# A change to a kernel

A Trainium2 kernel in raw Bass. Each change is traced through the code before it is run; then its result is given, and at the end why.

## The inputs

From the reference program:

~~~python
D_MODEL = 2048
BATCH = 1
SEQ = 256
DEPTH = 1
DEC_BATCH = 8
DEC_SEQ = 4
PAST_LEN = 2048
PAGE_SIZE = 128
D_A = D_MODEL
H_A = 8
DH_A = D_A // H_A
D_B = D_MODEL
G_B = 8
CHUNK = 128
CONV_W = 4
EPS = 1e-6
COLUMN_SPLITS = (("q", D_A), ("k", D_A), ("v", D_A), ("o", D_A), ("za", D_A),
                 ("ig", H_A), ("fg", H_A),
                 ("u", D_B), ("vb", D_B), ("zb", D_B),
                 ("ga", D_MODEL), ("gb", D_MODEL))
kernel_name = "hybrid_mlstm_gmlp_gated_decode_step"
_drawn_inputs = setup_inputs
def setup_inputs(seed: int = 0) -> dict:
    key = jax.random.key(seed)
    ks = jax.random.split(key, 24)
    f32 = jnp.float32
    nrm = lambda k, s, sc: (jax.random.normal(k, s, f32) * sc)
    n_cols = _n_cols()
    return {
        "x_prompt": nrm(ks[0], (BATCH, SEQ, D_MODEL), 1.0),
        "x_sample": nrm(ks[1], (DEC_BATCH, DEC_SEQ, D_MODEL), 1.0),
        "state_mlstm_C": nrm(ks[2], (DEC_BATCH, H_A, DH_A, DH_A), DH_A ** -0.5),
        "state_mlstm_n": nrm(ks[3], (DEC_BATCH, H_A, DH_A), DH_A ** -0.5),
        "state_mlstm_m": nrm(ks[4], (DEC_BATCH, H_A), 1.0),
        "state_conv_qk": nrm(ks[5], (DEC_BATCH, CONV_W - 1, 2 * D_A), 1.0),
        "g_pre": 1.0 + nrm(ks[6], (D_MODEL,), 0.05),
        "w_in": nrm(ks[7], (D_MODEL, n_cols), D_MODEL ** -0.5),
        "b_ig": nrm(ks[8], (H_A,), 0.1),
        "b_fg": jnp.linspace(3.0, 6.0, H_A, dtype=f32) + nrm(ks[9], (H_A,), 0.1),
        "w_conv": nrm(ks[10], (CONV_W, 2 * D_A), CONV_W ** -0.5),
        "b_conv": nrm(ks[11], (2 * D_A,), 0.02),
        "g_head": 1.0 + nrm(ks[12], (H_A, DH_A), 0.05),
        "ln_g": 1.0 + nrm(ks[13], (D_B,), 0.05),
        "ln_b": nrm(ks[14], (D_B,), 0.02),
        "w_s": nrm(ks[15], (G_B, CHUNK, CHUNK), 0.5 * CHUNK ** -0.5),
        "b_s": 1.0 + nrm(ks[16], (G_B, CHUNK), 0.1),
        "w_pa": nrm(ks[17], (D_A, D_MODEL), D_A ** -0.5),
        "w_pb": nrm(ks[18], (D_B, D_MODEL), D_B ** -0.5),
        "w_out": nrm(ks[19], (D_MODEL, D_MODEL), D_MODEL ** -0.5),
        "g_post": 1.0 + nrm(ks[20], (D_MODEL,), 0.05),
    }
def setup_inputs(seed=0):
    import zlib
    import numpy as np
    out = dict(_drawn_inputs(seed))
    spreads = {}
    factors = {'g_head': 3.454, 'ln_b': 2.792}
    for name, (base, spread) in spreads.items():
        noise = np.random.default_rng([zlib.crc32(name.encode()), seed]).standard_normal(out[name].shape)
        drawn = base * np.exp(spread * noise) if base else spread * noise
        out[name] = __import__('jax').numpy.asarray(drawn.astype(out[name].dtype))
    for name, factor in factors.items():
        out[name] = (out[name] * factor).astype(out[name].dtype)
    return out
~~~

## The kernel

This version passes the check below. Parts that the changes do not touch are left out, as marked.

~~~python
import concourse.bass as bass
from concourse import mybir
F32 = mybir.dt.float32
F32R = mybir.dt.float32r
ALU = mybir.AluOpType
ACT = mybir.ActivationFunctionType
ds = bass.ds
P = 128
D = 2048
KT = D // P
HEADS, DH = 8, 256
GROUPS = 8
TP, NB, TS = 256, 8, 4
S = NB * TS
T = TP + S
PW = 256
# ... lines 17 to 20 left out
XPS = HIST + TP
XPW = XPS + NB * (HIST + TS)
CW = XPW - HIST
HALVES = (slice(0, D // 2), slice(D // 2, D))
QUARTERS = tuple(slice(c, c + D // 4) for c in range(0, D, D // 4))
Y_PARTS = ([(P, 0, slice(c, c + D // 4)) for c in (0, D // 4)] + [(P, 0, slice(D // 2, D))]
# ... lines 27 to 32 stand in the diff
COL_Q, COL_K, COL_V, COL_O, COL_ZA = (D * i for i in range(5))
COL_IG = 5 * D
COL_U = COL_IG + 2 * HEADS
COL_VB, COL_ZB, COL_GA, COL_GB = (COL_U + D * i for i in range(1, 5))
V0, G0, MB0, H0, MA0, O0 = 0, 8, 24, 40, 80, 96
V_USE, G_USE, MB_USE, H_USE, MA_USE, O_USE = (0, 0), (4, 4), (12, 12), (20, 20), (44, 36), (52, 44)
PAIRS = 104
class Steps:
    def __init__(self, eng, sem, before=0):
        self.eng, self.sem, self.before, self.n = eng, sem, before, 0
    def __call__(self, ins):
        self.n += 1
        ins.then_inc(self.sem, 1)
        self.eng.wait_ge(self.sem, self.before + self.n)
def build(nc, x_prompt, x_sample, state_C, state_n, state_m, state_conv, g_pre, w_in, b_ig, b_fg,
# ... lines 48 to 51 left out
    class Area:
        def __init__(self, start):
            self.at = start
        def __call__(self, name, shape, dt=F32):
            n = 4
            for s in shape[1:]:
                n *= s
            t = nc.alloc_sbuf_tensor_at(name, shape, dt, offset=self.at)
            self.at += (n + 31) // 32 * 32
            assert self.at <= limit, (name, self.at, limit)
            return t
    fixed = Area(base)
    xh = fixed("xh", [P, KT, T], F32R)
    xl = fixed("xl", [P, KT, T], F32R)
    raw = fixed("raw", [P, CHUNKS, CK, PW])
# ... lines 67 to 83 left out
    nT = fixed("nT", [P, 2, NB * HEADS, 2], F32R)
# ... lines 85 to 89 left out
    phase = y_.at
# ... lines 91 to 116 left out
    ypost_end = b.at
    g = Area(yarea)
# ... lines 119 to 136 left out
    gqs = g("gqs", [96, T])
    gqs4 = g("gqs4", [96, P])
    gdx = g("gdx", [P, HEADS, NB])
    gmn = g("gmn", [HEADS, 1 + NB])
# ... lines 141 to 154 stand in the diff
    kst = a("kst", [P, DH], F32R)
# ... lines 156 to 165 stand in the diff
    vz = a("vz", [P, 2, T])
    og = a("og", [P, 2, T])
    tg = og
# ... lines 169 to 174 stand in the diff
    hst = a("hst", [P, 4, S])
    bcrow = a("bcrow", [P, T + S], F32R)
    ones8h = a("ones8h", [P, P], F32R)
    r3 = a("r3", [P, 3])
    q3 = a("q3", [P, 3])
    f3 = a("f3", [P, 3])
    a = Area(after_part)
# ... lines 182 to 185 left out
    a = Area(phase)
    vf_o = a("vf_o", [P, 2, 2, T])
    assert a.at <= after_part
    a = Area(yarea)
    otok = a("otok", [P, 3, D])
    gpost = a("gpost", [P, D])
    assert a.at <= phase
    xres = Area(base)("xres", [P, 3, D])
    a = Area(phase + 2 * 2 * T * 4)
    osq = a("osq", [P, 3, 8])
    squared = a("squared", [P, 3, PW])
    nout = a("nout", [(NB + 1) * HEADS, DH])
    ps = nc.alloc_psum_tensor("ps", [P, 8, 512], F32)
    def sem(name):
        return nc.alloc_semaphore(name)
    raw_landed = [sem(f"raw_landed{c}") for c in range(CHUNKS)]
    hi_ready, lo_ready, chunk_done = sem("hi_ready"), sem("lo_ready"), sem("chunk_done")
    slot_free = [sem("slot0_free"), sem("slot1_free")]
    x_in, par_in, gin, w_sp_in, ln_in = ([sem(f"x_in{t}") for t in range(3)], sem("par_in"), sem("gin"),
                                         sem("w_sp_in"), sem("ln_in"))
    x_norm_a, x_in_rest, x_sum = sem("x_norm_a"), sem("x_in_rest"), sem("x_sum")
    ws_row, wsb_mm, wsb_set, n_step = sem("ws_row"), sem("wsb_mm"), sem("wsb_set"), sem("n_step")
    n_turn, n_rows, tt_set = sem("n_turn"), sem("n_rows"), sem("tt_set")
    gw_zero, g_in, table_in = sem("gw_zero"), sem("g_in"), sem("table_in")
    consts, const_v, par_t, par_set = sem("consts"), sem("const_v"), sem("par_t"), sem("par_set")
    x_sq, x_var, x_rstd, x_norm, x_t, x_hi, x_lo = (sem(n) for n in (
        "x_sq", "x_var", "x_rstd", "x_norm", "x_t", "x_hi", "x_lo"))
    vf_set, tok_t, tok_ev = sem("vf_set"), sem("tok_t"), sem("tok_ev")
    of_set, otok_t, otok_ev = sem("of_set"), sem("otok_t"), sem("otok_ev")
    gw_hi, gw_lo, g_mm, g_dve, g_act_in, g_act = (sem(n) for n in (
        "gw_hi", "gw_lo", "g_mm", "g_dve", "g_act_in", "g_act"))
    g_rows, g_t, g_set, ws_t, ws_set, v_var, v_rstd, m_out = (sem(n) for n in (
        "g_rows", "g_t", "g_set", "ws_t", "ws_set", "v_var", "v_rstd", "m_out"))
    gb_in, pool_step = sem("gb_in"), sem("pool_step")
    vn_step, vn_ready, sp_mm, sp_used, yg_ready, yg_hi, vr_out, yg_lo = (sem(n) for n in (
        "vn_step", "vn_ready", "sp_mm", "sp_used", "yg_ready", "yg_hi", "vr_out", "yg_lo"))
    ma_sum, ma_hi, ma_lo = sem("ma_sum"), sem("ma_hi"), sem("ma_lo")
    h_const = sem("h_const")
    hst_in, c_in = sem("hst_in"), [sem("c_in0"), sem("c_in1")]
    hist_t, hist_set, bc_row, bc_mm, w_arg, w_exp = (sem(n) for n in (
        "hist_t", "hist_set", "bc_row", "bc_mm", "w_arg", "w_exp"))
    q_ev, k_ev, v_ev, conv_step, silu_q, silu_k, qm_set = (sem(n) for n in (
        "q_ev", "k_ev", "v_ev", "conv_step", "silu_q", "silu_k", "qm_set"))
    ct_t, ct_ev, s_mm, p_set, cn_set, cn_t, cst_ev = (sem(n) for n in (
        "ct_t", "ct_ev", "s_mm", "p_set", "cn_set", "cn_t", "cst_ev"))
    kt_t, kt_ev, kvs_t, kvs_ev, vt_t, vt_ev, num_mm, den_step, r_set, sq_set, var_set, rs_set, f_set = (
        sem(n) for n in ("kt_t", "kt_ev", "kvs_t", "kvs_ev", "vt_t", "vt_ev", "num_mm", "den_step", "r_set",
                         "sq_set", "var_set", "rs_set", "f_set"))
    h_set, ht_t, z_set, gate_set, yf_set, ya_hi, cp_mm, cp_ev, nn_ev, vm_set, cs_mm, cs_ev = (
        sem(n) for n in ("h_set", "ht_t", "z_set", "gate_set", "yf_set", "ya_hi", "cp_mm", "cp_ev",
                         "nn_ev", "vm_set", "cs_mm", "cs_ev"))
# ... lines 237 to 243 stand in the diff
        "x_again", "g_post_in", "o_sq", "osq_set", "o_var", "o_rstd", "y_set", "y_out"))
    def chunked(w):
        return w.rearrange("(c k p) n -> c p k n", k=CK, p=P)
    w_in_v, w_pa_v, w_pb_v, w_out_v = (chunked(w) for w in (w_in, w_pa, w_pb, w_out))
    xp_v = x_prompt.rearrange("o (n p) d -> p (o n) d", p=P)
    xs_v = x_sample.rearrange("b t d -> (b t) d")
    Cs_in = state_C.rearrange("b h (p v) k -> p b h (v k)", p=P)
    Cs_out = C_s.rearrange("b h (p v) k -> p b h (v k)", p=P)
    Cp_out = C_p.rearrange("o h (p v) k -> p (o h) (v k)", p=P)
    conv_in_v = state_conv.rearrange("b r (s n) -> (b r) s n", s=2)
    conv_p_v = conv_p.rearrange("o r (s n) -> (o r) s n", s=2)
    conv_s_v = conv_s.rearrange("b r (s n) -> (b r) s n", s=2)
    block = nc.Block()
    block.__enter__()
# ... lines 258 to 288 stand in the diff
        with sp.Fori(0, GROUPS) as i:
            load_pair(G0 + 2 * i, w_in_v, COL_U + PW * i)
            load_pair(G0 + 1 + 2 * i, w_in_v, COL_ZB + PW * i)
        with sp.Fori(0, 8) as i:
            load_pair(MB0 + 2 * i, w_in_v, COL_GB + PW * i)
# ... lines 294 to 300 stand in the diff
        for i in range(2):
            load_pair(O0 + i, w_out_v, PW * i)
        sp.wait_ge(chunk_done, 4 * O0)
        sp.dma_start(gpost[:], g_post.partition_broadcast(P)).then_inc(g_post_in, 16)
        with sp.Fori(2, 8) as i:
            load_pair(O0 + i, w_out_v, PW * i)
        sp.dma_start(xres[:, 0:2, :], xp_v).then_inc(x_again, 16)
        sp.dma_start(xres[0:S, 2, :], xs_v).then_inc(x_again, 16)
        y_rows = (y_prompt[0, 0:P, :], y_prompt[0, P:TP, :], y_sample.rearrange("b t d -> (b t) d"))
        for k, (n, t, cols) in enumerate(Y_PARTS):
            sp.wait_ge(y_set, k + 1)
            sp.dma_start(y_rows[t][:, cols], otok[0:n, t, cols]).then_inc(y_out, 16)
        sp.wait_ge(y_out, 16 * len(Y_PARTS))
    @block.tensor
    def _(pe):
        def chunk(pair, c, slot, free, mh_, ml_, pieces=None):
            pe.wait_ge(lo_ready, 4 * pair + (c + 1))
            if c == 0 and free is not None:
                pe.wait_ge(slot_free[slot], free)
            for kk in range(CK):
                k = CK * c + kk
                if pieces is not None:
                    pieces(k)
                for j in range(2):
                    out = ps[:, 2 * slot + j, 0:T]
                    cols = slice(P * j, P * j + P)
# ... lines 327 to 331 left out
        def turn(out_bank, src, j):
            for t in range(2):
                pe.transpose(ps[:, out_bank, PW * t + P * j:PW * t + P * j + P],
# ... lines 335 to 369 left out
        def w_s_corners():
            pe.wait_ge(ws_set, 2)
            nc.tensor.matmul(ps[:, 6, 0:S], rep4[:],
                             wsT[:, :, 0:TS], start=True, stop=True).then_inc(ws_t, 1)
# ... lines 374 to 384 left out
        def turn_v(s, pair, reused=True):
            pe.wait_ge(vf_set, pair + 1)
            if reused:
                pe.wait_ge(tok_ev, pair - 1)
# ... lines 389 to 394 left out
        def v_body(i, first=False, second=False):
            for s in range(2):
                for c in range(CHUNKS):
# ... lines 398 to 403 left out
                    if c == 1 and not (first and s == 0):
# ... lines 405 to 408 left out
                        if not (first or second):
                            pe.wait_ge(g_set, 1)
# ... lines 411 to 418 left out
        v_body(0, first=True)
# ... lines 420 to 422 left out
        def g_body(i, first=False):
            for c in range(CHUNKS):
# ... lines 425 to 427 left out
                if c == (3 if first else 2):
# ... lines 429 to 433 left out
                    for j in range(2):
                        cols = slice(P * j, P * j + P)
                        for t in range(2):
                            nc.tensor.matmul(ps[:, 4 + j, P * t:P * t + P], vn[:, t, cols],
                                             wsT[:, ds(i, 1), :].squeeze(1), start=True, stop=True)
                        last = nc.tensor.matmul(ps[:, 4 + j, TP:T], vn[:, 2, cols], wd[:, ds(i, 1), :].squeeze(1),
# ... lines 440 to 443 left out
        g_body(0, first=True)
# ... lines 445 to 453 left out
        def inter(h, b):
            pe.wait_ge(ct_lo, 8 * h + b + 1)
            if b == 0:
                pe.wait_ge(qm_set, h + 1)
            for kh in range(2):
# ... lines 459 to 465 stand in the diff
            pe.wait_ge(vm_set, 8 * h + b + 1)
            if b >= 3:
                pe.wait_ge(cs_ev, 8 * h + b - 2)
            for vh in range(2):
                last = nc.tensor.matmul(ps[:, NEW_BANK[b % 3], DH * vh:DH * vh + DH],
                                        vm[:, b % 4, vh::2], kst[:], start=True, stop=True)
            last.then_inc(cs_mm, 1)
        with pe.Fori(0, HEADS) as h:
            for c in range(CHUNKS):
                chunk(H0 + 5 * h, c, 0, H_USE[0] + 3 * h, xh, xl)
                if c == 2:
                    pe.wait_ge(bc_row, h + 1)
                    pe.wait_ge(hi_ready, 4 * (H0 + 1) + 1 + 20 * h)
                    nc.tensor.matmul(ps[:, X5, 0:T + S], ones8h[:], bcrow[:], start=True, stop=True
                                     ).then_inc(bc_mm, 1)
            for c in range(CHUNKS):
                chunk(H0 + 1 + 5 * h, c, 1, H_USE[1] + 2 * h, xh, xl)
# ... lines 483 to 487 left out
            for c in range(CHUNKS):
                chunk(H0 + 2 + 5 * h, c, 0, H_USE[0] + 1 + 3 * h, xh, xl)
                if c >= 1:
                    inter(h, c - 1)
            for c in range(CHUNKS):
                chunk(H0 + 3 + 5 * h, c, 1, H_USE[1] + 1 + 2 * h, xh, xl)
# ... lines 494 to 571 left out
        def turn_o(s, pair, reused=True):
            pe.wait_ge(of_set, pair + 1)
            if reused:
                pe.wait_ge(otok_ev, pair - 1)
            turn(4 + 2 * s, vf_o[:, s], 0)
            turn(4 + 2 * s, vf_o[:, s], 1).then_inc(otok_t, 1)
        def o_body(i, first=False, second=False):
# ... lines 579 to 592 left out
        o_body(0, first=True)
# ... lines 594 to 598 left out
    def _(act):
        def split_hi(pair, c, first=False):
            act.wait_ge(raw_landed[c], 16 * pair + 16)
            if not first:
                act.wait_ge(chunk_done, 4 * pair - 3 + c)
            nc.scalar.activation(whi[:, c], raw[:, c], ACT.Copy).then_inc(hi_ready, 1)
# ... lines 605 to 621 left out
        split_hi(0, 0, first=True)
# ... lines 623 to 639 left out
        nc.scalar.activation(wg2[:, :, 0:8], wg[:, :, 0:8], ACT.Copy).then_inc(gw_hi, 1)
        nc.scalar.activation(wg2[:, :, 32:40], wg[:, :, 8:16], ACT.Copy).then_inc(gw_hi, 1)
        def v_body(i, first=False, second=False):
            for s in range(2):
                pair = V0 + s + 2 * i
# ... lines 645 to 656 left out
                nc.scalar.activation(vf[:, s], results(s), ACT.Copy).then_inc(vf_set, 1)
                act.wait_ge(vf_set, 2 * i + s + 1)
                act.sem_inc(slot_free[s], 1)
        v_body(0, first=True)
# ... lines 661 to 663 left out
        def g_body(i, first=False):
# ... lines 665 to 668 left out
            nc.scalar.activation(uf[:], results(0), ACT.Copy).then_inc(slot_free[0], 1)
# ... lines 670 to 673 left out
            nc.scalar.activation(yh[:, ds(2 * i, 2), :], yf_g[:], ACT.Copy).then_inc(yg_hi, 1)
        g_body(0, first=True)
# ... lines 676 to 685 left out
        def to_padded(j, slot, done):
            nc.scalar.activation(xp[:, j:j + 2, HIST:XPS], ps[:, 2 * slot:2 * slot + 2, 0:TP],
                                 ACT.Copy).then_inc(done, 1)
            for jj in range(2):
                last = nc.scalar.activation(
                    xp[:, j + jj, XPS:XPW].rearrange("p (b t) -> p b t", t=HIST + TS)[:, :, HIST:],
                    ps[:, 2 * slot + jj, TP:T].rearrange("p (b t) -> p b t", t=TS), ACT.Copy)
                last.then_inc(done, 1)
        def silu(j, done):
            nc.scalar.activation(qk[:, j:j + 2, 0:TP], acc[:, :, 0:TP], ACT.Silu).then_inc(done, 1)
            for jj in range(2):
                nc.scalar.activation(
                    qk[:, j + jj, TP:T].rearrange("p (b t) -> p b t", t=TS),
# ... lines 699 to 709 stand in the diff
                if c == 3:
                    act.wait_ge(w_arg, h + 1)
                    nc.scalar.activation(W[:, 0:416], W[:, 0:416], ACT.Exp).then_inc(w_exp, 1)
            act.wait_ge(h_const, 1)
# ... lines 714 to 716 left out
            for c in range(CHUNKS):
                split_hi(H0 + 2 + 5 * h, c)
                if c == 0:
                    act.wait_ge(wsb_mm, h + 1)
                    nc.scalar.activation(wsb, ps[:, 4, 0:T], ACT.Copy).then_inc(wsb_set, 1)
# ... lines 722 to 727 left out
            for c in range(CHUNKS):
                split_hi(H0 + 3 + 5 * h, c)
# ... lines 730 to 733 left out
            nc.scalar.activation(vz[:], results(0), ACT.Copy).then_inc(v_ev, 1)
            act.wait_ge(v_ev, h + 1)
            act.sem_inc(slot_free[0], 1)
            for c in range(CHUNKS):
                split_hi(H0 + 4 + 5 * h, c)
# ... lines 739 to 745 left out
                if c == 3:
# ... lines 747 to 751 left out
                    nc.scalar.activation(vtok_h[0:S, 2, 0:DH], ps[0:S, 5, DH:2 * DH],
                                         ACT.Copy).then_inc(kvs_ev, 1)
            act.wait_ge(nn_ev, h + 1)
            nc.scalar.activation(og[:], results(1), ACT.Tanh, scale=0.5).then_inc(slot_free[1], 1)
            for c in range(CHUNKS):
                split_hi(H0 + 5 + 5 * h, c)
                if c == 0:
                    act.wait_ge(vt_t, h + 1)
                    nc.scalar.activation(vtok_h[:, 0:2, 0:DH], ps[:, 5, :].rearrange("p (t v) -> p t v", t=2),
                                         ACT.Copy).then_inc(vt_ev, 1)
                    act.wait_ge(inter_mm, 8 * h + 8)
                    nc.scalar.activation(vtok_h[S:2 * S, 2, :], ps[S:2 * S, 4, 0:DH + 2],
                                         ACT.Copy).then_inc(lo_rows, 1)
# ... lines 765 to 781 left out
            nc.scalar.activation(yh[:, ds(2 * h, 2), :], yf[:], ACT.Copy).then_inc(ya_hi, 1)
            act.wait_ge(cp_mm, h + 1)
            nc.scalar.activation(cpo[:], ps[:, 5, :].rearrange("p (v k) -> p v k", v=2),
                                 ACT.Copy).then_inc(cp_ev, 1)
            act.wait_ge(cp_ev, h + 1)
        with act.Fori(0, 8) as i:
# ... lines 788 to 795 left out
            nc.scalar.activation(mh[:, ds(2 * i, 2), :], sm[:], ACT.Copy, scale=0.5).then_inc(ma_hi, 1)
        def squares(s, pair):
            act.wait_ge(otok_t, pair + 1)
# ... lines 799 to 802 left out
        def o_body(i, first=False, second=False, last=False):
            for s in range(2):
# ... lines 805 to 813 left out
                nc.scalar.activation(vf_o[:, s], results(s), ACT.Copy).then_inc(of_set, 1)
# ... lines 815 to 817 left out
        o_body(0, first=True)
        with act.Fori(1, 3) as i:
            o_body(i)
        o_body(3, last=True)
        squares(1, 7)
    @block.vector
    def _(dve):
        def split_lo(pair, c):
            dve.wait_ge(hi_ready, 4 * pair + c + 1)
            nc.vector.tensor_tensor(wlo[:, c], raw[:, c], whi[:, c].bitcast(F32),
                                    ALU.subtract).then_inc(lo_ready, 1)
# ... lines 829 to 859 left out
        for k in range(KT):
# ... lines 861 to 865 left out
            nc.vector.scalar_tensor_tensor(xl[:, k, :], ps[:, x_bank(k), 0:T], par1[:, 32 + k:33 + k],
                                           xh[:, k, :].bitcast(F32), ALU.mult, ALU.subtract).then_inc(x_lo, 1)
        dve.wait_ge(gw_hi, 2)
        for j in range(2):
            nc.vector.tensor_tensor(wg2[:, :, 64 + 32 * j:72 + 32 * j], wg[:, :, 8 * j:8 * j + 8],
                                    wg2[:, :, 32 * j:32 * j + 8].bitcast(F32),
                                    ALU.subtract).then_inc(gw_lo, 1)
        nc.vector.memset(mv[:], 1.0).then_inc(v_var, 1)
        step = Steps(dve, g_dve)
# ... lines 875 to 885 left out
        def gates_b():
# ... lines 887 to 896 left out
            last = smp(gM)[:, :, TS - 1:TS]
            step(nc.vector.scalar_tensor_tensor(gx[:, 0:T], gM[:], -1.0, gbc[:], ALU.mult, ALU.subtract))
            step(nc.vector.tensor_scalar(gx[:, T:T + TP], ga_[:, 0:TP], gM[:, TP - 1:TP], None, ALU.subtract))
            step(nc.vector.tensor_tensor(gx[:, T + TP:2 * T].rearrange("p (b t) -> p b t", t=TS), smp(ga_),
                                         last.broadcast_to([HEADS, NB, TS]), ALU.subtract))
            step(nc.vector.tensor_tensor(gx[:, 2 * T:2 * T + S].rearrange("p (b t) -> p b t", t=TS),
                                         bc(m0[:], 2, [HEADS, NB, TS]), smp(gM), ALU.subtract))
            nc.vector.tensor_tensor(gx[:, 2 * T + S:], m0[:], last.squeeze(2), ALU.subtract
                                    ).then_inc(g_act_in, 1)
            nc.vector.memset(wsr[:].bitcast(F32), 0.0)
            step(nc.vector.memset(nb[:].bitcast(F32), 0.0))
            step(nc.vector.tensor_scalar(nb[0:HEADS, 0:T], gM[:], -1.0, None, ALU.mult))
            nc.vector.scalar_tensor_tensor(nb[LO:LO + HEADS, 0:T], gM[:], -1.0, nb[0:HEADS, 0:T].bitcast(F32),
                                           ALU.mult, ALU.subtract)
            nc.vector.tensor_tensor(gmn[:, 0:1], gbc[:, TP - 1:TP], gM[:, TP - 1:TP], ALU.add)
            step(nc.vector.tensor_tensor(gmn[:, 1:], smp(gbc)[:, :, TS - 1:TS].squeeze(2), last.squeeze(2), ALU.add))
        def gates_c():
# ... lines 914 to 916 left out
            step(nc.vector.tensor_scalar(gqs[64:72, :], gy[:, T:2 * T], DH ** -0.5, None, ALU.mult))
            step(nc.vector.tensor_scalar(wsr[0:HEADS, :], gy[:, T:2 * T], DH ** -0.5, None, ALU.mult))
            nc.vector.scalar_tensor_tensor(wsr[LO:LO + HEADS, :], gy[:, T:2 * T], DH ** -0.5,
                                           wsr[0:HEADS, :].bitcast(F32), ALU.mult, ALU.subtract)
            nc.vector.tensor_copy(gqs4[:].rearrange("p (n s) -> p n s", s=S), bc(gqs[:, TP:T], 1, [96, P // S, S]))
            step(nc.vector.tensor_copy(nb[0:HEADS, T:], gy[:, 2 * T:2 * T + S]))
            nc.vector.tensor_tensor(nb[LO:LO + HEADS, T:], gy[:, 2 * T:2 * T + S], nb[0:HEADS, T:].bitcast(F32),
                                    ALU.subtract)
            nc.vector.tensor_tensor(gdx[0:HEADS], bc(gy[:, 2 * T + S:], 1, [HEADS, HEADS, NB]),
                                    bc(eye8[0:HEADS], 2, [HEADS, HEADS, NB]), ALU.mult).then_inc(g_rows, 1)
        def gates_d():
            n_turned = ps[:, 7, 384:512].rearrange("p (k n) -> p k n", k=2)
            dve.wait_ge(g_t, 1)
# ... lines 930 to 941 stand in the diff
            nc.vector.tensor_copy(rep4[0:TS, 0:S].rearrange("p (b t) -> p b t", t=TS),
                                  bc(ident[0:TS, 0:TS], 1, [TS, NB, TS]))
            for q in range(2):
# ... lines 945 to 947 left out
        def w_s_blocks():
            dve.wait_ge(ws_t, 2)
            nc.vector.tensor_tensor(wd[0:S].rearrange("p g (b t) -> p g b t", t=TS),
                                    bc(ps[0:S, 6, 0:S].rearrange("p (g t) -> p g t", t=TS), 2, [S, GROUPS, NB, TS]),
                                    bc(blk01[:].rearrange("p (b t) -> p b t", t=TS), 1, [S, GROUPS, NB, TS]),
                                    ALU.mult).then_inc(ws_set, 1)
        def from_turned(s, pair, col):
            dve.wait_ge(tok_t, pair + 1)
            b = 4 + 2 * s
            for t in range(2):
                nc.vector.bn_stats(vstat[:, t, ds(pair, 1), :], ps[:, b, PW * t:PW * t + PW])
            nc.vector.bn_stats(vstat[0:S, 2, ds(pair, 1), :], ps[0:S, b + 1, 0:PW])
            nc.vector.tensor_copy(vtok[:, 0:2, ds(col, PW)], ps[:, b, :].rearrange("p (t v) -> p t v", t=2))
            nc.vector.tensor_copy(vtok[0:S, 2, ds(col, PW)], ps[0:S, b + 1, 0:PW]).then_inc(tok_ev, 1)
        def v_body(i, small={}):
            for s in range(2):
                for c in range(CHUNKS):
                    split_lo(V0 + 1 + s + 2 * i, c)
                    if c == 1 and (s, c, 0) not in small:
                        from_turned(1 - s, 2 * i + s - 1, 2 * PW * i + PW * (s - 1))
# ... lines 968 to 973 left out
        def layer_norm_stats():
# ... lines 975 to 980 left out
            nc.vector.tensor_scalar(stat[:], mv[:, :, 1:2].squeeze(2), EPS, None, ALU.add).then_inc(v_var, 1)
            nc.vector.tensor_scalar(nmu[:], mv[:, :, 0:1].squeeze(2), -1.0, None, ALU.mult).then_inc(v_var, 1)
        def g_body(i, first=False):
# ... lines 984 to 995 left out
            col = ds(DH * i, DH)
# ... lines 997 to 1004 left out
            nc.vector.tensor_tensor(vn[0:S, 2, :], vn[0:S, 2, :], lnb[0:S, col], ALU.add).then_inc(vn_ready, 1)
            for c in range(1 if first else 0, CHUNKS):
                split_lo(G0 + 1 + 2 * i, c)
            for c in range(CHUNKS):
                split_lo(G0 + 2 + 2 * i, c)
                if c == 0:
                    dve.wait_ge(sp_mm, i + 1)
                    dve.wait_ge(slot_free[0], G_USE[0] + i + 1)
                    nc.vector.tensor_tensor(tt_g[:, :, 0:TP].rearrange("p j (n t) -> p j n t", t=P),
                                            ps[:, 4:6, 0:TP].rearrange("p j (n t) -> p j n t", t=P),
                                            bsb[:, ds(i, 1), :].unsqueeze(1).broadcast_to([P, 2, 2, P]), ALU.add)
                    nc.vector.tensor_tensor(tt_g[:, :, TP:T].rearrange("p j (n t) -> p j n t", t=TS),
                                            ps[:, 4:6, TP:T].rearrange("p j (n t) -> p j n t", t=TS),
                                            bsb[:, ds(i, 1), 0:TS].unsqueeze(1).broadcast_to([P, 2, NB, TS]),
# ... lines 1019 to 1025 left out
            nc.vector.tensor_tensor(yl[:, ds(2 * i, 2), :], yf_g[:], yh[:, ds(2 * i, 2), :].bitcast(F32),
                                    ALU.subtract).then_inc(yg_lo, 1)
        g_body(0, first=True)
        with dve.Fori(1, GROUPS) as i:
            g_body(i)
        with dve.Fori(0, 8) as i:
# ... lines 1032 to 1036 left out
            dve.wait_ge(part_free, i + 1)
            nc.vector.scalar_tensor_tensor(part[:], tg[:], 1.0, ps[:, 2:4, 0:T], ALU.add,
                                           ALU.mult).then_inc(slot_free[1], 1)
        dve.wait_ge(vr_out, 32 * GROUPS)
        nc.vector.memset(qm[:].bitcast(F32), 0.0)
        nc.vector.memset(CTh[:].bitcast(F32), 0.0)
        nc.vector.memset(xp[:, :, 0:HIST], 0.0)
# ... lines 1044 to 1050 stand in the diff
        nc.vector.memset(q3[:], 1.0)
        nc.vector.memset(f3[:], 1.0)
        nc.vector.memset(W[:], 0.0)
        nc.vector.memset(ones8h[:].bitcast(F32), 1.0).then_inc(h_const, 1)
# ... lines 1055 to 1066 left out
                    ins.then_inc(conv_step, 1)
        def own(part_):
            return qm[:, :, part_:part_ + NB * (2 * S + TS)].rearrange(
                "p k (b x) -> p k b x", x=2 * S + TS)[:, :, :, 0:TS]
# ... lines 1071 to 1092 stand in the diff
                                           ALU.mult, ALU.add).then_inc(cs_ev, 1)
        with dve.Fori(0, HEADS) as h:
            nc.vector.tensor_scalar(bcrow[:], nb[:].bitcast(F32), eye8[:, ds(h, 1)], None, ALU.mult).then_inc(bc_row, 1)
            for c in range(CHUNKS):
                split_lo(H0 + 1 + 5 * h, c)
                if c == 1:
# ... lines 1099 to 1102 left out
                    for j in range(4):
                        last = nc.vector.tensor_copy(
                            xp[:, j, XPS:XPW].rearrange("p (b t) -> p b t", t=HIST + TS)[:, :, 0:HIST],
                            hT[:, j, 0:HIST * NB].rearrange("p (b t) -> p b t", t=HIST))
                    last.then_inc(hist_set, 1)
                if c == 2:
                    dve.wait_ge(bc_mm, h + 1)
                    nc.vector.tensor_copy(scb[:], bc(ps[:, 5, T:T + S], 1, [P, 2, S]))
                    nc.vector.tensor_scalar(W[:, P:TP], ps[:, 5, P:TP], gq[:, 0, ds(h, 1)], None, ALU.add)
                    for t, (lo, n, at, mask) in enumerate(((0, P, 0, 0), (P, P, TP, 0), (TP, S, 384, P))):
                        last = nc.vector.scalar_tensor_tensor(
                            W[:, at:at + n], ps[:, 5, lo:lo + n], gq[:, t, ds(h, 1)], keep_w[:, mask:mask + n],
                            ALU.add, ALU.min)
# ... lines 1116 to 1124 stand in the diff
                    dve.wait_ge(q_ev, 3 * h + 3)
                    dve.wait_ge(hist_set, h + 1)
                    conv(h, 0, 0, (0, 1))
                if c == 1:
                    conv(h, 0, 0, (2, 3))
# ... lines 1130 to 1148 stand in the diff
                    conv(h, 2, 16, (2, 3))
                if c == 2:
                    nc.vector.tensor_copy(cn[:, :, 0:3], xp[:, :, TP:XPS])
                    for j in range(4):
                        last = nc.vector.tensor_copy(
                            cn[:, j, 3:27].rearrange("p (b t) -> p b t", t=3),
                            xp[:, j, XPS:XPW].rearrange("p (b t) -> p b t", t=HIST + TS)[:, :, TS:])
# ... lines 1156 to 1159 left out
                if c == 3:
                    dve.wait_ge(silu_k, 3 * h + 3)
                    nc.vector.tensor_copy(kv4[:, 0].rearrange("p j (n s) -> p j n s", s=S),
                                          bc(qk[:, 2:4, TP:T], 2, [P, 2, P // S, S])).then_inc(kv4_set, 1)
                    dve.wait_ge(wsb_set, h + 1)
                    for j in range(2):
                        nc.vector.scalar_tensor_tensor(
                            acc[:, j, 0:TP], qk[:, 2 + j, 0:TP], 1.0, wsb[:, 0:TP], ALU.mult, ALU.mult,
                            accum_out=nacc[:, j, NB, ds(h, 1)])
                    ns = Steps(dve, n_step, 2 * h)
                    ns(nc.vector.tensor_tensor(scb[:], qk[:, 2:4, TP:T], bc(wsb[:, TP:T], 1, [P, 2, S]), ALU.mult))
                    added = og[:, 1, TP:TP + 2 * NB].rearrange("p (k b) -> p k b", k=2)
                    ns(nc.vector.tensor_reduce(added, scb[:].rearrange("p k (b t) -> p k b t", t=TS),
                                               mybir.AxisListType.X, ALU.add))
                    of_head = nacc[:, :, 0:NB, ds(h, 1)].squeeze(3)
                    nc.vector.tensor_tensor(of_head, of_head, added, ALU.add).then_inc(nn_ev, 1)
            for c in range(CHUNKS):
                split_lo(H0 + 4 + 5 * h, c)
                if c == 2:
                    dve.wait_ge(v_ev, h + 1)
# ... lines 1180 to 1185 stand in the diff
                    nc.vector.scalar_tensor_tensor(W[:, 0:384], ps[:, 5, 0:384], DH ** -0.5, W[:, 0:384],
                                                   ALU.mult, ALU.mult)
                    nc.vector.tensor_copy(W[S:2 * S, 384:416], ident[S:2 * S, S:2 * S])
                    nc.vector.scalar_tensor_tensor(W[0:S, 384:416], ps[0:S, 5, 384:416], DH ** -0.5,
                                                   W[0:S, 384:416], ALU.mult, ALU.mult).then_inc(p_set, 1)
                if c == 3:
                    dve.wait_ge(kvs_ev, h + 1)
                    for rows in (slice(S, 2 * S), slice(3 * S, P)):
                        nc.vector.scalar_tensor_tensor(kst[rows], ps[rows, 5, 0:DH], gq[rows, 2, ds(h + 64, 1)],
                                                       kst[rows].bitcast(F32), ALU.mult, ALU.subtract)
                    nc.vector.tensor_tensor(vst[2 * S:P], ps[2 * S:P, 5, DH:2 * DH], vst[2 * S:P].bitcast(F32),
                                            ALU.subtract).then_inc(st_lo, 1)
# ... lines 1198 to 1200 left out
            for c in range(CHUNKS):
                split_lo(H0 + 5 + 5 * h, c)
# ... lines 1203 to 1207 left out
                if c == 1:
# ... lines 1209 to 1215 left out
                    den(nc.vector.tensor_tensor(q3[:], q3[:], gq[:, :, ds(h + 32, 1)].squeeze(2), ALU.max))
# ... lines 1217 to 1238 left out
            nc.vector.tensor_tensor(yl[:, ds(2 * h, 2), :], yf[:], yh[:, ds(2 * h, 2), :].bitcast(F32),
                                    ALU.subtract).then_inc(ya_lo, 1)
# ... lines 1241 to 1246 left out
        with dve.Fori(0, 8) as i:
# ... lines 1248 to 1259 left out
            nc.vector.scalar_tensor_tensor(ml[:, ds(2 * i, 2), :], sm[:], 0.5,
                                           mh[:, ds(2 * i, 2), :].bitcast(F32), ALU.mult,
                                           ALU.subtract).then_inc(ma_lo, 1)
        def from_turned_o(s, pair, col):
            dve.wait_ge(o_sq, pair + 1)
# ... lines 1265 to 1269 left out
        def o_body(i, first=False, last=False):
# ... lines 1271 to 1282 left out
        o_body(0, first=True)
        with dve.Fori(1, 3) as i:
            o_body(i)
        o_body(3, last=True)
# ... lines 1287 to 1297 left out
    def _(pool):
        step = Steps(pool, pool_step)
# ... lines 1300 to 1341 left out
        step(nc.gpsimd.memset(blk01[:], 1.0))
        select(tri01[:], [[1, P]], 0, -1, 0.0)
        select(blk01[:], [[1, S]], 0, -1, 0.0)
        nc.gpsimd.affine_select(out=blk01[:].rearrange("p (b t) -> p b t", t=TS),
                                in_=blk01[:].rearrange("p (b t) -> p b t", t=TS), compare_op=ALU.is_ge,
                                fill=0.0, base=0, pattern=[[-TS, NB], [0, TS]],
# ... lines 1348 to 1359 left out
        with pool.Fori(0, GROUPS) as i:
            pool.wait_ge(vn_ready, i + 1)
            pool.nop(nofuse=True)
# ... lines 1363 to 1365 left out
        def load_c(h, half_):
            pool.dma_start(Cin[:, 4 * half_:4 * half_ + 4].rearrange("p b v k -> p b (v k)"),
                           Cs_in[:, 4 * half_:4 * half_ + 4, ds(h, 1)].rearrange("p b o n -> p (b o) n")).then_inc(c_in[half_], 16)
        def blocks_of(rows, h, s, g):
            return rows[:, s, ds(DH * h, DH)].rearrange("r (a f) -> r a f", a=2)[:, :, g:g + S]
        def load_hist(h):
            for g in range(0, P, S):
# ... lines 1373 to 1378 stand in the diff
        pool.wait_ge(vr_out, 32 * GROUPS)
        load_c(0, 0)
# ... lines 1381 to 1386 stand in the diff
            pool.dma_start(part_d[ds(i, 1)].squeeze(0), part[:].rearrange("p j t -> p (j t)")).then_inc(part_out, 16)
            pool.wait_ge(part_out, 16 * i + 16)
            pool.sem_inc(part_free, 1)
        def h_body(h, more=True):
            pool.wait_ge(cst_ev, h + 1)
            pool.nop(nofuse=True)
            for g in range(0, P, S):
                for s in range(2):
                    pool.dma_start(blocks_of(conv_p_v, h, s, g), cst[g:g + 3, 2 * s:2 * s + 2, :]).then_inc(cst_out, 16)
                    pool.dma_start(blocks_of(conv_s_v, h, s, g), cst[g + 3:g + 27, 2 * s:2 * s + 2, :]
# ... lines 1397 to 1425 stand in the diff
        def load_part(i):
            pool.dma_start(part[:].rearrange("p j t -> p (j t)"), part_d[ds(i, 1)].squeeze(0)).then_inc(part_in, 16)
        load_part(0)
        with pool.Fori(1, 8) as i:
            pool.wait_ge(ma_sum, i)
            pool.nop(nofuse=True)
# ... lines 1432 to 1437 left out
        for s, n in ((m_out, 2), (vr_out, 16), (cst_out, 128), (nn_out, 2), (cp_out, 8), (cs_out[0], 8),
                     (cs_out[1], 8)):
# ... lines 1440 to 1443 left out
_OUTS = [(1, TP, D), (NB, TS, D), (1, HEADS, DH, DH), (1, HEADS, DH), (1, HEADS), (1, HIST, 2 * D), (1, P, D),
         (NB, HEADS, DH, DH), (NB, HEADS, DH), (NB, HEADS), (NB, HIST, 2 * D), (NB, TS, D)]
def kernel(**inputs):
# ... lines 1447 to 1456 left out
    for n, shape in enumerate(_OUTS):
        args.append(nc.dram_tensor(f"out_{n}_dram", shape, F32, kind="ExternalOutput").ap())
# ... lines 1459 to 1461 left out
~~~

## The check

Each version is built for the chip and then run in the instruction-level simulator with its race detector on. The run must end, and the outputs must be finite and agree with the reference within bounds. A version can fail by a data race, a semaphore race, a deadlock, NaN or inf, wrong values, a read of memory that it has not written, or a refusal by the build. The simulator fills memory that was never written with NaN and refuses most reads of bytes that still belong to an earlier tile. The race detector takes semaphore waits and drains, with what follows from them, as order. Queue order serves between TensorE's matmuls and transposes, except in the row-tile case below; on another engine it does not order a compute instruction's write after an earlier compute instruction's read, whatever the distance. It also counts as data races, when nothing orders them, two engines on one PSUM bank and 32-partition quadrant, reads included; two matmuls from different row tiles of one tiling mode into one bank and quadrant; and two Pool instructions in which different Q7 cores both read or both write the same 16 partitions, the cores being counted from each operand's start partition. A wait on an engine's compute instruction covers its earlier compute instructions. Most reads of SBUF or PSUM bytes last written under another tensor's name are refused, padding included.

## Change 1, to the kernel above

~~~diff
--- before.py
+++ after.py
@@ -27,6 +27,10 @@
            + [(P, 1, slice(c, c + D // 2)) for c in (0, D // 2)] + [(S, 2, slice(0, D))])
 LO = 32
 NEW_BANK = (2, 3, 5)
+BLOCK_LOADS = 16
+def rows_of(g):
+    return slice(32 * g, 32 * g + 32)
+KEY_BLOCKS = [(rows_of(n // 2), rows_of(n % 4), n % 2, n // 4) for n in range(8)]
 EPS = 1e-6
 MASKED = -30000.0
 NEVER = -3.0e38
@@ -141,14 +145,14 @@
     ones8 = g("ones8", [P, P])
     assert g.at <= phase
     a = Area(phase)
+    Xb = a("Xb", [P, NB, 8, 2, 32])
     part = a("part", [P, 2, T])
     part_d = nc.dram_tensor("part_d", (8, P, 2 * T), F32)
-    a = Area(phase)
-    Xb = a("Xb", [P, 8, 4, 64])
     after_part = a.at
     a = Area(after_part)
     Cin = a("Cin", [P, NB, 2, DH])
-    Yb = a("Yb", [P, 2, 4, NB, 64])
+    CTl = nc.alloc_sbuf_tensor_at("CTl", [P, 2, 2, DH], F32R, offset=a.at)
+    Yb = a("Yb", [P, 2, 2, DH])
     CTh = a("CTh", [P, 2, DH + 2], F32R)
     ktok = a("ktok", [P, 3, DH])
     vtok_h = a("vtok_h", [P, 3, DH + 2])
@@ -156,10 +160,10 @@
     vst = a("vst", [P, DH], F32R)
     W = a("W", [P, 512])
     scb = a("scb", [P, 2, S])
+    qp = a("qp", [P, 2, S])
     qk = a("qk", [P, 4, T])
     vm = nc.alloc_sbuf_tensor_at("vm", [P, 4, XPW], F32R, offset=a.at)[:, :, 4:4 + DH]
     xp = a("xp", [P, 4, XPW])
-    cpo = nc.alloc_sbuf_tensor_at("cpo", [P, 2, DH], F32, offset=a.at)
     kv4 = a("kv4", [P, 2, 2, P])
     hb = a("hb", [P, 3, DH])
     acc = hb[:].rearrange("p t d -> p (t d)")[:, 0:2 * XPW].rearrange("p (j c) -> p j c", j=2)
@@ -169,6 +173,7 @@
     wsb = og[:, 0, :]
     yf = og
     qm = a("qm", [P, 2, S + NB * (2 * S + TS)], F32R)
+    cpo = a("cpo", [P, 2, DH])
     cn = a("cn", [P, 4, S])
     cst = a("cst", [P, 4, S])
     hT = a("hT", [P, 4, S])
@@ -237,7 +242,7 @@
     q_step, ct_lo, lo_rows = sem("q_step"), sem("ct_lo"), sem("lo_rows")
     inter_mm = sem("inter_mm")
     ya_lo, st_lo, kv4_set = sem("ya_lo"), sem("st_lo"), sem("kv4_set")
-    xb_set, y_in = sem("xb_set"), [sem("y_in0"), sem("y_in1")]
+    block_in, block_turned = [sem("block_in0"), sem("block_in1")], sem("block_turned")
     part_free, part_out, part_in = sem("part_free"), sem("part_out"), sem("part_in")
     cst_out, cp_out, nn_out, cs_out = sem("cst_out"), sem("cp_out"), sem("nn_out"), [sem("cs_out0"), sem("cs_out1")]
     x_again, g_post_in, o_sq, osq_set, o_var, o_rstd, y_set, y_out = (sem(n) for n in (
@@ -258,31 +263,19 @@
     def x_bank(k):
         return 2 + k % 6
     def of_c(b):
-        return Yb[:, :, :, b, :]
-    def by_group(t):
-        return t[:, :, 0:DH].rearrange("p k (g r) -> p k g r", g=4)
+        return Yb[:, b % 2]
     @block.sync
     def _(sp):
         sp.dma_start(xt[:, 0, :], xp_v[:, 0, :]).then_inc(x_in[0], 16)
         sp.dma_start(xt[0:S, 2, :], xs_v).then_inc(x_in[2], 16)
         sp.dma_start(xt[:, 1, HALVES[0]], xp_v[:, 1, HALVES[0]]).then_inc(x_in[1], 16)
         sp.dma_start(xt[:, 1, HALVES[1]], xp_v[:, 1, HALVES[1]]).then_inc(x_in_rest, 16)
-        def move_blocks(h, half_, g):
-            if g == 0:
-                sp.wait_ge(xb_set, 8 * h + 4 * half_ + 4)
-                sp.nop(nofuse=True)
-            rows = slice(32 * g, 32 * g + 32)
-            for to in range(4):
-                sp.dma_start(Yb[32 * to:32 * to + 32, :, g, 4 * half_:4 * half_ + 4, :],
-                             Xb[rows].rearrange("p (k g) b r -> p k g b r", g=4)[:, :, to]).then_inc(y_in[half_], 16)
-        def load_pair(pair, w, col, first=False, after=None):
+        def load_pair(pair, w, col, first=False):
             for c in range(CHUNKS):
                 if not first:
                     sp.wait_ge(lo_ready, 4 * pair - 3 + c)
                     sp.nop(nofuse=True)
                 sp.dma_start(raw[:, c], w[c, :, :, ds(col, PW)]).then_inc(raw_landed[c], 16)
-                if after is not None:
-                    move_blocks(*after, c)
         load_pair(V0, w_in_v, COL_VB, first=True)
         with sp.Fori(1, 8) as i:
             load_pair(V0 + i, w_in_v, COL_VB + PW * i)
@@ -294,7 +287,7 @@
             load_pair(MB0 + 1 + 2 * i, w_pb_v, PW * i)
         with sp.Fori(0, HEADS) as h:
             for j, col in enumerate((COL_Q, COL_K, COL_V, COL_O, COL_ZA)):
-                load_pair(H0 + j + 5 * h, w_in_v, col + PW * h, after=(h, j - 2) if j in (2, 3) else None)
+                load_pair(H0 + j + 5 * h, w_in_v, col + PW * h)
         with sp.Fori(0, 8) as i:
             load_pair(MA0 + 2 * i, w_in_v, COL_GA + PW * i)
             load_pair(MA0 + 1 + 2 * i, w_pa_v, PW * i)
@@ -459,7 +452,7 @@
                 nc.tensor.matmul(ps[:, X4, 0:DH + 2], qm[:, kh, 2 * S * b:2 * S * b + P], CTh[:, kh, :],
                                  start=(b == 0 and kh == 0), stop=False, skip_group_check=True)
                 last = nc.tensor.matmul(ps[:, X4, 0:DH], qm[:, kh, 2 * S * b:2 * S * b + P],
-                                        of_c(b)[:, kh].bitcast(F32R), start=False,
+                                        CTl[:, b % 2, kh], start=False,
                                         stop=(b == NB - 1 and kh == 1), skip_group_check=True)
             last.then_inc(inter_mm, 1)
         def new_state(h, b):
@@ -699,11 +692,10 @@
                     acc[:, jj, XPS:XPW].rearrange("p (b t) -> p b t", t=HIST + TS)[:, :, 0:TS],
                     ACT.Silu).then_inc(done, 1)
         def ct_copy(h, b):
-            if b % 4 == 0:
-                act.wait_ge(y_in[b // 4], 256 * h + 256)
+            act.wait_ge(block_turned, 8 * h + b + 1)
             if b > 0:
                 act.wait_ge(inter_mm, 8 * h + b)
-            nc.scalar.activation(by_group(CTh), of_c(b), ACT.Copy).then_inc(ct_ev, 1)
+            nc.scalar.activation(CTh[:, :, 0:DH], of_c(b), ACT.Copy).then_inc(ct_ev, 1)
         with act.Fori(0, HEADS) as h:
             for c in range(CHUNKS):
                 split_hi(H0 + 1 + 5 * h, c)
@@ -930,12 +922,15 @@
             nc.vector.tensor_copy(gq[:, 0:2, :], ps[:, 5, 256:448].rearrange("p (t q) -> p t q", t=2))
             nc.vector.tensor_copy(dec_bc[:], ps[:, 5, 448:512])
             nc.vector.tensor_copy(gq[:, 2, :], ps[:, 7, 256:352])
-            step(nc.vector.tensor_copy(nT[:, :, :, 0], n_turned))
+            for out_, in_, kt_out, kt_in in KEY_BLOCKS:
+                last = nc.vector.tensor_copy(nT[out_, kt_out, :, 1].bitcast(F32), n_turned[in_, kt_in, :])
+            step(last)
+            step(nc.vector.tensor_copy(nT[:, :, :, 0], nT[:, :, :, 1].bitcast(F32)))
             nc.vector.tensor_tensor(nacc[:, :, 0:NB, :], n_turned.rearrange("p k (b h) -> p k b h", h=HEADS),
                                     bc(dec_bc[:].rearrange("p (h b) -> p b h", b=NB), 1, [P, 2, NB, HEADS]),
                                     ALU.mult)
-            nc.vector.tensor_tensor(nT[:, :, :, 1], n_turned, nT[:, :, :, 0].bitcast(F32), ALU.subtract
-                                    ).then_inc(g_set, 1)
+            nc.vector.tensor_tensor(nT[:, :, :, 1], nT[:, :, :, 1].bitcast(F32), nT[:, :, :, 0].bitcast(F32),
+                                    ALU.subtract).then_inc(g_set, 1)
         def w_s_masked():
             dve.wait_ge(ws_t, 1)
             dve.wait_ge(consts, 2)
@@ -1044,7 +1039,6 @@
         nc.vector.memset(vtok_h[:, 2, 0:DH], 0.0)
         nc.vector.memset(vtok_h[:, :, DH:DH + 1], 1.0)
         nc.vector.memset(vtok_h[:, :, DH + 1:DH + 2], 0.0)
-        dve.wait_ge(part_free, 9)
         nc.vector.memset(hb[:], 0.0)
         nc.vector.memset(cn[:, :, 27:S], 0.0)
         nc.vector.memset(r3[:], 1.0)
@@ -1071,22 +1065,23 @@
         def ct_split(h, b):
             dve.wait_ge(ct_ev, 8 * h + b + 1)
             nc.vector.tensor_copy(CTh[:, :, DH:DH + 2], nT[:, :, ds(h + 8 * b, 1), :].squeeze(2).bitcast(F32))
-            nc.vector.tensor_tensor(of_c(b).bitcast(F32R), of_c(b), by_group(CTh).bitcast(F32),
+            nc.vector.tensor_tensor(CTl[:, b % 2], of_c(b), CTh[:, :, 0:DH].bitcast(F32),
                                     ALU.subtract).then_inc(ct_lo, 1)
         def turn_blocks(h, b):
             if b % 4 == 0:
-                dve.wait_ge(c_in[b // 4], 16 * h + 16)
-            if b == 4:
-                dve.wait_ge(y_in[0], 256 * h + 256)
-            for vh in range(2):
-                last = nc.vector.transpose(Xb[:, :, b % 4, vh::2], Cin[:, b, vh, :])
-            last.then_inc(xb_set, 1)
+                dve.wait_ge(block_in[b // 4], BLOCK_LOADS * 16 * (h + 1))
+            if b >= 2:
+                dve.wait_ge(inter_mm, 8 * h + b - 1)
+            nc.vector.transpose(of_c(b).rearrange("p k (j s) -> p j k s", s=32),
+                                Xb[:, b]).then_inc(block_turned, 1)
         def of_sequence(h, b):
             if b >= 4:
                 dve.wait_ge(cs_mm, 8 * h + b - 3)
             nc.vector.tensor_scalar(vm[:, b % 4, :], vst[:].bitcast(F32), mask8[:, b:b + 1], None,
                                     ALU.mult).then_inc(vm_set, 1)
         def add_state(h, b):
+            if b % 4 == 0:
+                dve.wait_ge(c_in[b // 4], 16 * h + 16)
             dve.wait_ge(cs_mm, 8 * h + b + 1)
             nc.vector.scalar_tensor_tensor(Cin[:, b], Cin[:, b], dec_bc[:, ds(8 * h + b, 1)],
                                            ps[:, NEW_BANK[b % 3], :].rearrange("p (v k) -> p v k", v=2),
@@ -1116,9 +1111,6 @@
                     last.then_inc(w_arg, 1)
                     nc.vector.tensor_scalar(bcrow[:, 0:T], wsr[:].bitcast(F32), eye8[:, ds(h, 1)], None,
                                             ALU.mult).then_inc(ws_row, 1)
-                if c >= 2:
-                    for b in (2 * c - 4, 2 * c - 3):
-                        turn_blocks(h, b)
             for c in range(CHUNKS):
                 split_lo(H0 + 2 + 5 * h, c)
                 if c == 0:
@@ -1130,19 +1122,20 @@
                 if c == 3:
                     dve.wait_ge(silu_q, 3 * h + 3)
                     qs = Steps(dve, q_step, 2 * h)
-                    qs(nc.vector.tensor_tensor(scb[:], qk[:, 0:2, TP:T], scb[:], ALU.mult))
-                    scaled = scb[:].rearrange("p k (b t) -> p k b t", t=TS)
+                    for out_, in_, kt_out, kt_in in KEY_BLOCKS:
+                        last = nc.vector.tensor_tensor(qp[out_, kt_out, :], qk[in_, kt_in, TP:T], scb[in_, kt_in, :],
+                                                       ALU.mult)
+                    qs(last)
+                    scaled = qp[:].rearrange("p k (b t) -> p k b t", t=TS)
                     qs(nc.vector.tensor_copy(own(0), scaled))
                     last = nc.vector.tensor_tensor(own(S), scaled, own(0).bitcast(F32), ALU.subtract)
                     last.then_inc(qm_set, 1)
-                    for b in (4, 5):
-                        turn_blocks(h, b)
+                    turn_blocks(h, 0)
             for c in range(CHUNKS):
                 split_lo(H0 + 3 + 5 * h, c)
                 ct_split(h, c)
+                turn_blocks(h, c + 1)
                 if c == 0:
-                    for b in (6, 7):
-                        turn_blocks(h, b)
                     dve.wait_ge(k_ev, 3 * h + 3)
                     conv(h, 2, 16, (0, 1))
                 if c == 1:
@@ -1180,6 +1173,8 @@
                     nc.vector.tensor_copy(kv4[:, 1].rearrange("p j (n s) -> p j n s", s=S),
                                           bc(vz[:, :, TP:T], 2, [P, 2, P // S, S])).then_inc(kv4_set, 1)
                 ct_split(h, 4 + c)
+                if c < 3:
+                    turn_blocks(h, 5 + c)
                 if c == 0:
                     dve.wait_ge(s_mm, h + 1)
                     dve.wait_ge(w_exp, h + 1)
@@ -1373,6 +1368,13 @@
                 for s in range(2):
                     pool.dma_start(hst[g:g + HIST * NB, 2 * s:2 * s + 2, :], blocks_of(conv_in_v, h, s, g)
                                    ).then_inc(hst_in, 16)
+        C_blocks = state_C.rearrange("b h (j s) k -> s b h j k", s=32)
+        def load_blocks(h, half_):
+            for b in range(4 * half_, 4 * half_ + 4):
+                for g in range(4):
+                    pool.dma_start(Xb[rows_of(g), b].rearrange("s j k r -> s j (k r)"),
+                                   C_blocks[:, b, ds(h, 1), :, 64 * g:64 * g + 64].squeeze(1)
+                                   ).then_inc(block_in[half_], 16)
         pool.sem_inc(part_free, 1)
         pool.wait_ge(yg_lo, GROUPS)
         pool.wait_ge(tt_set, GROUPS)
@@ -1381,6 +1383,8 @@
         load_c(0, 1)
         step(nc.gpsimd.memset(hst[:], 0.0))
         load_hist(0)
+        load_blocks(0, 0)
+        load_blocks(0, 1)
         with pool.Fori(0, 8) as i:
             pool.wait_ge(slot_free[1], MB_USE[1] + 1 + i)
             pool.nop(nofuse=True)
@@ -1397,29 +1401,28 @@
                                    ).then_inc(cst_out, 16)
             if more:
                 load_hist(h + 1)
+                for half_ in range(2):
+                    pool.wait_ge(block_turned, 8 * h + 4 * half_ + 4)
+                    pool.nop(nofuse=True)
+                    load_blocks(h + 1, half_)
             pool.wait_ge(var_set, h + 1)
             nc.gpsimd.tensor_tensor(rstd[:], stat[:], half[:], ALU.pow).then_inc(rs_set, 1)
-            def store_c(half_):
+            pool.wait_ge(cp_ev, h + 1)
+            pool.nop(nofuse=True)
+            pool.dma_start(Cp_out[:, ds(h, 1)].rearrange("p o n -> p (o n)"),
+                           cpo[:].rearrange("p v k -> p (v k)")).then_inc(cp_out, 16)
+            for half_ in range(2):
                 pool.wait_ge(cs_ev, 8 * h + 4 * half_ + 4)
                 pool.nop(nofuse=True)
                 pool.dma_start(Cs_out[:, 4 * half_:4 * half_ + 4, ds(h, 1)].rearrange("p b o n -> p (b o) n"),
                                Cin[:, 4 * half_:4 * half_ + 4].rearrange("p b v k -> p b (v k)")).then_inc(cs_out[half_], 16)
-            store_c(0)
-            if more:
-                pool.wait_ge(cs_out[0], 16 * h + 16)
-                pool.nop(nofuse=True)
-                load_c(h + 1, 0)
-            pool.wait_ge(cp_ev, h + 1)
-            pool.nop(nofuse=True)
-            pool.dma_start(Cp_out[:, ds(h, 1)].rearrange("p o n -> p (o n)"),
-                           cpo[:].rearrange("p v k -> p (v k)")).then_inc(cp_out, 16)
-            store_c(1)
             if more:
                 pool.wait_ge(cst_out, 256 * h + 256)
                 pool.wait_ge(cp_out, 16 * h + 16)
-                pool.wait_ge(cs_out[1], 16 * h + 16)
-                pool.nop(nofuse=True)
-                load_c(h + 1, 1)
+                for half_ in range(2):
+                    pool.wait_ge(cs_out[half_], 16 * h + 16)
+                    pool.nop(nofuse=True)
+                    load_c(h + 1, half_)
         with pool.Fori(0, HEADS - 1) as h:
             h_body(h)
         h_body(HEADS - 1, more=False)
~~~

### Trace

**Step 1, the hunks.**
- Constants: `BLOCK_LOADS = 16`, `rows_of`, `KEY_BLOCKS`.
- Layout: `Xb` becomes [P,8,8,2,32] at `phase`, with `part` behind it. `Yb` shrinks to [P,2,2,DH], `CTl` takes the same bytes, `qp` is new, and `cpo` leaves the bytes of `kv4`.
- Semaphores: `block_in` (two) and `block_turned` replace `y_in` and `xb_set`.
- Sync: `move_blocks` goes.
- Tensor: `inter` reads `CTl`.
- Scalar: `ct_copy` waits on `block_turned`.
- Vector: `nT` is permuted; the `part_free` wait goes; `turn_blocks` reads `Xb` and moves later; q goes through `qp`; the `c_in` waits move to `add_state`.
- Pool: `load_blocks` is new, and the end of `h_body` is reordered.

**Step 2, space.** `Xb` takes 8·8·2·32·4 = 16384 bytes and `part` 2304, so `after_part` rises from phase+8192 to phase+18688, which is +10496. `Yb` drops from 16384 to 4096. `cpo` adds 2048 and `qp` 256. The net is +512 bytes; `limit` is not printed, so the total cannot be formed. `vf_o` needs 4608 bytes, below `after_part`.

**Step 3, is the key order right?** The load puts C[v=32j+s, key=64g+32k+r] at `Xb[32g+s, b, j, k, r]`. The 32x32 transposes give `Yb[32g+r, k, 32j+s]`, so partition 32g+r of tile k holds key 64g+32k+r, with v in natural order. `KEY_BLOCKS` n=5 gives out rows 64..95, in rows 32..63, kt_out 1, kt_in 1. Natural key 32·5 = 160 is tile 1, row 32; the new place is g=2, k=1, and 64·2+32 = 160. n=0 and n=7 agree too. `qp` and `nT` use the same list, and `nacc` still reads `n_turned` in natural order. Values hold.

**Step 4, operands.** Each `qp` product has two SBUF inputs on `in_`, the same start quadrant, which is what the Trainium skill's VectorE page asks. `scb` is one row broadcast to all partitions. The `nT` copies have one PSUM input. `step(last)` covers all eight copies before `nT[:, :, :, 1]` is read. The low-part subtract is in place over exactly matching bytes. The DMA shapes are [32,8,64] on both sides.

**Step 5, names of the `Yb`/`CTl` bytes.** `transpose` writes `Yb[:, b % 2]`, the Scalar copy and `ct_split` read it as `Yb`, `ct_split` then writes `CTl[:, b % 2]`, and `inter` reads `CTl`. Every read matches the last writer's name.

**Step 6, reuse of a slot, and deadlock.** For b=2, `dve.wait_ge(inter_mm, 8 * h + b - 1)` asks for 8h+1, which is `inter(0)`, the last reader of slot 0. For b=7 it asks 8h+6, `inter(5)`. On Vector, `ct_split(h, 4)` already waits for `ct_ev`, whose copy waited `inter_mm` 8h+4; `turn_blocks(h, 5)` then asks the same 8h+4. In the pair before, `ct_split(h, 1)` implies 8h+1, and `turn_blocks(h, 2)` asks 8h+1. No new cycle appears.

**Step 7, `block_in`.** Four b times four g is 16 loads per half, so 256 per head. The wait is 256(h+1). Reloading half 0 waits `block_turned` 8h+4, half 1 waits 8h+8. Counts agree, and no reload is in flight with the old wait.

**Step 8, first loads over the phase area.** `load_blocks(0, …)` follows the `yg_lo`, `tt_set` and `vr_out` waits, so finished gMLP work is covered. The wait printed before Vector's write of `part` at phase+16384 is on `part_free`, first met by the early increment; which gMLP buffer lay there is left out. The removed `part_free` 9 wait protected `part` from `Xb`, and they no longer overlap.

**Step 9, `cpo`.** It used to lie on `kv4` (its offset is taken after `xp`). The `kv4` write of the next head came behind `turn_blocks(h, 4)`, whose `c_in[1]` wait followed Pool's `cp_out` wait. Now `cpo` is alone. Its next Scalar write comes after the `yf` of that head, which depends on the `rs_set` of that head. Pool issues that after the earlier `h_body`, including `pool.wait_ge(cp_out, 16 * h + 16)`. Closed.

**Step 10, what else rode on the early `c_in` wait?** Pool in `h_body(h)` reads `cst` by DMA, incrementing `cst_out`. It waits `cst_out` 256h+256 only before `load_c(h + 1, …)`. In the old code Vector passed `c_in[1]` in `turn_blocks(h+1, 4)`, at c=3 of the H0+2 split loop, before `cn` was refilled at c=2 of the H0+3 loop. So the refill of `cst` was ordered behind the old DMA reads.

Now `c_in` is first met in `add_state(h+1, 0)`, which needs `cs_mm`. That needs `vm` from `vst`, finished by `st_lo` at c=3 of the H0+4 loop.

**Step 11, is `cst` rewritten before that?** Its refill is in left-out lines. The layout, `cn` and `cst` both [P,4,32] with stores from `cst[g:g + 3]` per 32 partitions, fits a 32x32 turn shortly after `cn`, and `cst_ev` is the first wait of `h_body`.

Does another wait carry `cst_out` into head h+1? `hst_in` and `block_in` for h+1, issued from `h_body(h)`, precede Pool's `cst_out` wait, and `rs_set` h+1 does too. For h=0, after `cst_ev` 1, Pool starts 16 stores, none of which `block_in` counts. The Trainium skill's DMA page names the completion semaphore as the ordering that a kernel author has. No printed `cst_out` wait on Vector orders the head-1 write of `cst` behind the head-0 store reads; a `cst_out` wait in the left-out lines would be the only closure.

**Step 12, `Cin`.** `add_state(h, 0)` and `(h, 4)` wait `c_in` 16h+16, and Pool reloads after `cs_out`. Both halves close. The final `cst_out` drain does not help between heads.

**Step 13, weighing.** Arithmetic, counts, slots and names hold. The exposed place is `cst`: the order it had through `c_in[1]` has moved past its likely rewrite, while Pool still waits `cst_out` only ahead of `load_c`. `part` over an unseen gMLP buffer is a weaker second. The forecast is a data race on `cst` between the earlier head's store and the next head's write, with room for an unseen explicit wait.

Verdict before the run: it fails with a data race (chance of passing: 38 in 100).

### Result

The version passed the check.

## Why change 1 passed

A near version failed with a data race:

~~~text
RaceCondition: Single-core race (core 0)
READ(Cin_120) without proper synchronization with prior op WRITE(Cin_120) that updates c_in0 to 32, but this READ only waited on c_in0 >= 16. The prior op is SDMA packets on SWDGE queue 0 (qPoolDynamic) engines 0,1,2,3,4,5,6,7,8,9,10,11,12,13,14,15 (#136 on engine 0).
[cut]
~~~

From that version to this one:

~~~diff
--- before.py
+++ after.py
@@ -1081,4 +1081,6 @@
                                     ALU.mult).then_inc(vm_set, 1)
         def add_state(h, b):
+            if b % 4 == 0:
+                dve.wait_ge(c_in[b // 4], 16 * h + 16)
             dve.wait_ge(cs_mm, 8 * h + b + 1)
             nc.vector.scalar_tensor_tensor(Cin[:, b], Cin[:, b], dec_bc[:, ds(8 * h + b, 1)],
~~~

The riskiest move takes the `c_in` wait out of `turn_blocks`. In the kernel before the change, `turn_blocks` read `Cin`, so its `dve.wait_ge(c_in[b // 4], 16 * h + 16)` also covered the later in-place update in `add_state`. Now `turn_blocks` reads `Xb` and waits on `block_in`, which `load_blocks` increments. From head 1 on, that says nothing about the same head's `load_c`, a separate transfer on `c_in` that Pool issues later.

The same wait in `add_state`, under `if b % 4 == 0`, restores the order. Pool loads sequences 0 to 3 and 4 to 7 as two halves, so b=0 and b=4 cover all eight; head 1 asks for 32.

The near version differs only by lacking those two lines. Its message names a read of `Cin` against the load that takes `c_in0` to 32, the first-half load for head 1, with only 16 waited for. The reader is likely head 1's `add_state`; the message does not name it. No printed `c_in` wait gave the near version the 16.

The deciding rule is on the DMA page of the Trainium skill and in the message: loaded data counts as landed only at the full completion count. `cs_mm` follows from `vm` and `kst` and does not supply it.

On a chip. No chip run of this version is shown, and a pass in the simulator leaves that open.

The trace in hindsight. Steps 10 and 11 led the forecast astray. The loss of the old `c_in[1]` order before the next head's `cn` refill was real, but step 11 placed the rewrite of `cst` from buffer shapes ("fits a 32x32 turn shortly after `cn`"). The write is left out, so step 13 could not rank a race there. Step 11 also went too far in calling a `cst_out` wait "the only closure": a write placed behind `add_state(h+1, 0)` would be ordered too, because its `c_in` wait follows `load_c(h + 1, half_)`, which Pool issues only after `pool.wait_ge(cst_out, 256 * h + 256)`. The run shows that `cst` is ordered, not by which line.

Step 12 reached the decisive wait and closed it correctly, in one sentence, without setting `block_in` apart from `c_in`. The printed pair `load_blocks` and `load_c`, with different semaphores, showed that this line carries the change.

Step 6 skipped slot reuse across heads. It closes in print except for the place of the `silu` calls, which are left out: Scalar waits `act.wait_ge(inter_mm, 8 * h + 8)`, its later `silu_q` increments come behind that, and Vector waits `dve.wait_ge(silu_q, 3 * h + 3)` before `turn_blocks(h, 0)`. The space sum of step 2, +512 bytes, recounts correctly. The fault forecast on `cst` is not in the passing version.

To carry over. When a reader of a DMA-loaded buffer is switched to a second copy with its own semaphore, find every remaining reader of the first buffer that relied on the moved wait, and check that each now waits for the full count of its own load for that trip.
